# A change to a kernel

A Trainium2 kernel in Tile. Each change is traced through the code before it is run; then its result is given, and at the end why.

## The reference

~~~python
import numpy as np
def setup_inputs():
    B, N = 8, 2176
    return {
        "a": np.random.randn(B, N, N).astype(np.float32),
        "b": np.random.randn(B, N, N).astype(np.float32),
    }
def reference(a, b):
    prod = np.matmul(a, b)
    traces = np.diagonal(prod, axis1=1, axis2=2).sum(axis=-1)
    return traces.astype(np.float32)
import numpy as _np_drawn
_drawn = setup_inputs
def setup_inputs():
    _np_drawn.random.seed(228853995)
    return _drawn()
~~~

## The kernel

This version passes the check below.

~~~python
from contextlib import ExitStack
import concourse.bass as bass
import concourse.tile as tile
from concourse import mybir
from concourse._compat import with_exitstack
class Counted:
    def __init__(self, nc, name):
        self.sem, self.count = nc.alloc_semaphore(name), 0
    def by(self, ins, n=1):
        ins.then_inc(self.sem, n)
        self.count += n
        return self.count
@with_exitstack
def kernel_body(
    ctx: ExitStack,
    tc: tile.TileContext,
    a: bass.AP,
    b: bass.AP,
    out: bass.AP,
):
    nc = tc.nc
    P = 128
    BATCH, N, N2 = a.shape
    assert N == N2 and N % P == 0
    NT = N // P
    SIX, FIVE = 6, 5
    TWICE = 2 * SIX
    assert TWICE + FIVE == NT
    LAST = BATCH - 1
    bf16 = mybir.dt.bfloat16
    f32 = mybir.dt.float32
    MUL, ADD = mybir.AluOpType.mult, mybir.AluOpType.add
    SLOTS = 3
    HALF = 8 * P
    const = ctx.enter_context(tc.tile_pool(name="const", bufs=1))
    big = ctx.enter_context(tc.tile_pool(name="big", bufs=1))
    psum = ctx.enter_context(tc.tile_pool(name="psum", bufs=1, space=bass.MemoryType.PSUM))
    at = big.tile([P, NT, N], bf16, tag="at")
    a_six = big.tile([P, TWICE, N], bf16, tag="a_six")
    b_six = big.tile([P, TWICE, N], bf16, tag="b_six")
    five = big.tile([P, FIVE, N], bf16, tag="five")
    identity32 = const.tile([P, P], f32, tag="identity32")
    identity16 = const.tile([P, P], bf16, tag="identity16")
    ones = const.tile([P, 1], f32, tag="ones")
    sums = const.tile([P, 2 * LAST], f32, tag="sums")
    late = const.tile([P, 8], f32, tag="late")
    diagonal = const.tile([P, P], bf16, tag="diagonal")
    result = const.tile([P, BATCH], f32, tag="result")
    slots = [psum.tile([P, 8, P], f32, tag=f"aT{k}", name=f"aT{k}") for k in range(SLOTS)]
    trace_ps = psum.tile([P, P], f32, tag="trace")
    total = psum.tile([1, 2 * LAST + 1], f32, tag="total")
    groups = [(0, SIX), (SIX * P, SIX), (TWICE * P, FIVE)]
    def tiles_of(rows, start, m):
        words = rows.bitcast(f32)
        dst = at[:, :, start:start + P * m].rearrange("q v (p r) -> q v p r", r=m)
        pairs, singles = [], []
        for first, bm in groups:
            v = first // P
            if bm % 2 == 0:
                for t in range(bm // 2):
                    pairs.append((v + 2 * t, first // 2 + t, bm // 2))
            else:
                singles += [(v + r, first + r, bm) for r in range(bm)]
        for v, c0, step in pairs:
            yield (
                [(f32, r, words[:, r, c0:c0 + step * (P - 1) + 1:step]) for r in range(m)],
                dst[:, v:v + 2, :, :],
                lambda ps: ps[:, 0:m, :].bitcast(bf16).rearrange("q r (p s) -> q s p r", s=2),
            )
        each = 16 // m
        for at0 in range(0, len(singles), each):
            some = singles[at0:at0 + each]
            yield (
                [
                    (bf16, n * m + r, rows[:, r, c0:c0 + step * (P - 1) + 1:step])
                    for n, (_, c0, step) in enumerate(some) for r in range(m)
                ],
                dst[:, some[0][0]:some[0][0] + len(some), :, :],
                lambda ps, k=len(some): ps.bitcast(bf16).rearrange("q a b -> q (a b)")[
                    :, 0:k * m * P
                ].rearrange("q (n r p) -> q n p r", r=m, p=P),
            )
    six_tiles = [
        t for g in range(2)
        for t in tiles_of(a_six[:, g * SIX:(g + 1) * SIX, :], g * SIX * P, SIX)
    ]
    five_tiles = list(tiles_of(five, TWICE * P, FIVE))
    tiles = five_tiles + six_tiles
    EACH, HEAD = len(tiles), len(five_tiles)
    SECOND = HEAD + len(six_tiles) // 2
    on_vector = [n for n in range(EACH) if n % 4 == 3]
    on_scalar = [n for n in range(EACH) if n % 4 != 3]
    def flat(t):
        return t.rearrange("p r k -> p (r k)")
    def six(src):
        return src[0:TWICE * P, :].rearrange("(g p r) k -> p g (r k)", g=2, r=SIX)
    def rows_of(src, start, m, r0, r1):
        return src[start:start + P * m, :].rearrange("(p r) k -> p (r k)", r=m)[:, r0 * N:r1 * N]
    by_twos = "p (g r) k -> p g (r k)"
    def last_b(v):
        if v < TWICE:
            return b_six[:, v, :]
        return five[:, v - TWICE, :]
    class Piece:
        def __init__(self, v0, v1, lo=0, hi=N):
            self.v0, self.v1, self.lo, self.hi = v0, v1, lo, hi
            t, base = (b_six, 0) if v0 < TWICE else (five, TWICE)
            start, m = next((s, m) for s, m in groups if s <= v0 * P < s + m * P)
            r0, r1 = v0 - start // P, v1 - start // P
            assert r1 <= m and (v1 - v0 == 1 or (lo, hi) == (0, N))
            self.dst = flat(t[:, v0 - base:v1 - base, :])[:, lo:hi + (v1 - v0 - 1) * N]
            src = b[LAST, start:start + P * m, :].rearrange("(p r) k -> p (r k)", r=m)
            self.src = src[:, r0 * N + lo:(r1 - 1) * N + hi]
    pieces = [
        Piece(0, 6), Piece(6, 10), Piece(10, 12), Piece(12, 14), Piece(14, 15), Piece(15, 16),
        Piece(16, 17, 6 * P, N), Piece(16, 17, 2 * P, 6 * P), Piece(16, 17, 0, 2 * P),
    ]
    shares = [
        (0, N, 0), (0, N, 0), (0, 0, 7), (0, 0, 6), (0, N, 0), (HALF, N, 2),
        (6 * P, 11 * P, 0), (0, 0, 0), (0, 0, 0),
    ]
    with tc.tile_critical(no_gpsimd_drain=True) as section:
        def counted(name):
            return Counted(nc, name)
        first_row = counted("first_row")
        d_a6, d_a5, d_b6, d_b5 = (counted(f"load_{x}") for x in ("a6", "a5", "b6", "b5"))
        d_half = [counted(f"half{g}") for g in range(2)]
        d_late = [counted(f"late{n}") for n in range(len(pieces))]
        zeros, ready, cast = counted("zeros"), counted("ready"), counted("cast")
        moved, made = nc.alloc_semaphore("moved"), nc.alloc_semaphore("made")
        free = [nc.alloc_semaphore(f"free{k}") for k in range(SLOTS)]
        scalar_done, vector_done = counted("scalar_done"), counted("vector_done")
        product, early, added = counted("product"), counted("early"), counted("added")
        parts, summed, resulted = counted("parts"), counted("summed"), counted("resulted")
        stored, idle = counted("stored"), nc.alloc_semaphore("idle")
        sp = nc.sync
        words = flat(b_six[:, 0:2, :].bitcast(f32))
        first_row.by(sp.dma_start(out=words, in_=rows_of(a[0], TWICE * P, FIVE, 0, 1)), 16)
        gp = nc.gpsimd
        arrivals = []
        def fetch(count, dst, src, opens=0):
            reached = count.by(gp.dma_start(out=dst, in_=src), 16)
            if opens:
                arrivals.append((count.sem, reached, opens))
        for n in range(BATCH):
            if n == 0:
                fetch(d_a5, flat(five[:, 1:FIVE, :]), rows_of(a[0], TWICE * P, FIVE, 1, FIVE), 1)
            else:
                gp.wait_ge(product.sem, 2 * n - 1)
                fetch(d_a5, flat(five), rows_of(a[n], TWICE * P, FIVE, 0, FIVE), 1)
                gp.wait_ge(made, EACH * n)
            if n < LAST:
                fetch(d_a6, a_six.rearrange(by_twos, g=2), six(a[n]), 2)
            else:
                for g in range(2):
                    fetch(
                        d_half[g], flat(a_six[:, g * SIX:(g + 1) * SIX, :]),
                        rows_of(a[n], g * SIX * P, SIX, 0, SIX), 1,
                    )
            if n == 0:
                gp.wait_ge(zeros.sem, 2)
                for t in (identity32, identity16):
                    ready.by(gp.affine_select(
                        out=t, in_=t, compare_op=mybir.AluOpType.not_equal, fill=1.0, base=0,
                        pattern=[[-1, P]], channel_multiplier=1,
                    ))
            if n < LAST:
                gp.wait_ge(made, EACH * n + HEAD)
                fetch(d_b5, flat(five), rows_of(b[n], TWICE * P, FIVE, 0, FIVE))
                if n == 0:
                    gp.wait_ge(cast.sem, 2)
                else:
                    gp.wait_ge(product.sem, 2 * n)
                fetch(d_b6, b_six.rearrange(by_twos, g=2), six(b[n]))
                continue
            gp.wait_ge(product.sem, 2 * n)
            for k, piece in enumerate(pieces):
                if piece.v0 == TWICE:
                    gp.wait_ge(made, EACH * n + HEAD)
                fetch(d_late[k], piece.dst, piece.src)
        for _ in range(20):
            gp.sem_inc(idle)
        gp.drain()
        sp.wait_ge(cast.sem, 2)
        for sem, reached, opens in arrivals:
            sp.wait_ge(sem, reached)
            sp.sem_inc(moved, opens)
        pe = nc.tensor
        pe.wait_ge(ready.sem, 3)
        for k in range(SLOTS):
            pe.sem_inc(free[k])
        with pe.Fori(0, BATCH):
            for n, (moves, _, _) in enumerate(tiles):
                if n in (0, HEAD, SECOND):
                    pe.wait_ge(moved, 1).then_inc(moved, -1)
                ps = slots[n % SLOTS]
                pe.wait_ge(free[n % SLOTS], 1).then_inc(free[n % SLOTS], -1)
                for dtype, place, src in moves:
                    if dtype == f32:
                        last = pe.transpose(ps[:, place, :], src, identity32)
                    else:
                        ps16 = ps.bitcast(bf16).rearrange("q a b -> q (a b)")
                        last = pe.transpose(ps16[:, place * P:(place + 1) * P], src, identity16)
                last.then_inc(made, 1)
        pe.wait_ge(product.sem, 2 * LAST)
        early.by(pe.matmul(total[:, 0:2 * LAST], ones, sums, start=True, stop=True))
        pe.wait_ge(scalar_done.sem, BATCH)
        pe.wait_ge(vector_done.sem, BATCH)
        work = []
        for k, (piece, (lo, hi, more)) in enumerate(zip(pieces, shares)):
            mine = []
            for v in range(piece.v0, piece.v1):
                row = last_b(v)
                for c in range(piece.lo, piece.hi, P):
                    if not lo <= c < hi:
                        mine.append((k, at[:, v, c:c + P], row[:, c:c + P]))
            work += mine
            if more:
                x = at[:, piece.v1 - 1, :]
                work += [(k, x[:, 0:P], x[:, 0:4 * P])] * more
        waited, real = -1, [w for w in work if w[2].shape[-1] == P]
        for w in work:
            k, x, y = w
            if k != waited:
                pe.wait_ge(d_late[k].sem, 16)
                waited = k
            if y.shape[-1] == P:
                ins = pe.matmul(trace_ps, x, y, start=w is real[0], stop=w is real[-1])
            else:
                pe.matmul(slots[0][:, 0:4, :], x, y, start=True, stop=True)
        added.by(ins)
        middle = N // 2
        act = nc.scalar
        act.wait_ge(first_row.sem, 16)
        cast.by(act.copy(out=five[:, 0, :middle], in_=words[:, :middle]))
        for n in range(BATCH):
            for t in on_scalar:
                _, dst, view = tiles[t]
                if t == on_scalar[0] and n:
                    act.wait_ge(product.sem, 2 * n)
                act.wait_ge(made, EACH * n + t + 1)
                ins = act.copy(out=dst, in_=view(slots[t % SLOTS]))
                if t != on_scalar[-1]:
                    ins.then_inc(free[t % SLOTS], 1)
                else:
                    scalar_done.by(ins)
        dve = nc.vector
        ready.by(dve.memset(ones, 1.0))
        for t in (identity32, identity16):
            zeros.by(dve.memset(t, 0.0))
        dve.wait_ge(first_row.sem, 16)
        cast.by(dve.tensor_copy(out=five[:, 0, middle:], in_=words[:, middle:]))
        def multiply_reduce(x, y, acc, out=None):
            return dve.tensor_tensor_reduce(
                out=x if out is None else out, in0=x, in1=y, scale=1.0, scalar=0.0,
                op0=MUL, op1=ADD, accum_out=acc,
            )
        for n in range(BATCH):
            for t in on_vector:
                _, dst, view = tiles[t]
                if t == on_vector[0] and n:
                    dve.wait_ge(product.sem, 2 * n)
                dve.wait_ge(made, EACH * n + t + 1)
                ins = dve.tensor_copy(out=dst, in_=view(slots[t % SLOTS]))
                if t != on_vector[-1]:
                    ins.then_inc(free[t % SLOTS], 1)
                else:
                    vector_done.by(ins)
            dve.wait_ge(vector_done.sem, n + 1).then_inc(free[on_vector[-1] % SLOTS], 1)
            dve.wait_ge(scalar_done.sem, n + 1).then_inc(free[on_scalar[-1] % SLOTS], 1)
            if n == LAST:
                continue
            for k, (load, t, v0) in enumerate(((d_b5, five, TWICE), (d_b6, b_six, 0))):
                dve.wait_ge(load.sem, 16 * (n + 1))
                product.by(multiply_reduce(
                    flat(at[:, v0:v0 + t.shape[1], :]), flat(t), sums[:, 2 * n + k:2 * n + k + 1],
                ))
        dve.wait_ge(early.sem, 1)
        dve.reduce_sum(
            out=result[:1, 0:LAST],
            in_=total[:, 0:2 * LAST].rearrange("o (b n) -> o b n", n=2),
            axis=mybir.AxisListType.X,
        )
        cols = 0
        for k, (piece, (lo, hi, _)) in enumerate(zip(pieces, shares)):
            if hi > lo:
                dve.wait_ge(d_late[k].sem, 16)
                t, base = (b_six, 0) if piece.v0 < TWICE else (five, TWICE)
                if piece.v1 - piece.v0 > 1:
                    x = flat(at[:, piece.v0:piece.v1, :])
                    y = flat(t[:, piece.v0 - base:piece.v1 - base, :])
                else:
                    x, y = at[:, piece.v0, lo:hi], last_b(piece.v0)[:, lo:hi]
                parts.by(multiply_reduce(x, y, late[:, cols:cols + 1]))
                cols += 1
        dve.wait_ge(added.sem, 1)
        parts.by(multiply_reduce(identity32, trace_ps, late[:, cols:cols + 1], out=diagonal))
        cols += 1
        for c in range(cols):
            pe.wait_ge(parts.sem, c + 1)
            ins = pe.matmul(
                total[:, 2 * LAST:], ones, late[:, c:c + 1], start=c == 0, stop=c == cols - 1,
            )
        summed.by(ins)
        dve.wait_ge(summed.sem, 1)
        resulted.by(dve.tensor_copy(out=result[:1, LAST:], in_=total[:, 2 * LAST:]))
        sp.wait_ge(resulted.sem, 1)
        stored.by(sp.dma_start(
            out=out.rearrange("(a b) -> a b", a=1), in_=result[:1, :],
        ), 16)
    landed = gp.to_reg(16)
    awaited = gp.wait_ge(stored.sem, landed).then_inc(stored.sem, 1)
    tc.add_manual_dep(
        awaited.ins, section.name,
        mybir.DependencyInfo(mybir.DependencyClass.NoSync, mybir.DependencyReason.DATA),
    )
_INS = ['a', 'b']
_OUTS = [((8,), 'float32')]
def kernel(**inputs):
    import numpy as _np
    import concourse.bacc as _bacc
    import concourse.tile as _tile
    from concourse import mybir as _mybir
    from concourse.bass_utils import run_bass_kernel_spmd as _run
    nc = _bacc.Bacc("TRN2", target_bir_lowering=False, num_devices=1)
    arrays, args = {}, []
    for name in _INS:
        a = _np.ascontiguousarray(inputs[name])
        if a.dtype.kind in "iu":
            a = a.astype(_np.int64)
        arrays[f"in_{name}_dram"] = a
        args.append(nc.dram_tensor(f"in_{name}_dram", a.shape, _mybir.dt.from_np(a.dtype), kind="ExternalInput").ap())
    for i, (shape, dtype) in enumerate(_OUTS):
        dt = _mybir.dt.from_np(_np.dtype(dtype))
        args.append(nc.dram_tensor(f"out_{i}_dram", shape, dt, kind="ExternalOutput").ap())
    with _tile.TileContext(nc) as tc:
        kernel_body(tc, *args)
    r = _run(nc, [arrays], core_ids=[0])
    got = tuple(r.results[0][f"out_{i}_dram"] for i in range(len(_OUTS)))
    return got[0]
~~~

## The check

Each version is built for the chip and then run in the instruction-level simulator with its race detector on. The run must end, and the outputs must be finite and agree with the reference within bounds. A version can fail by a data race, a semaphore race, a deadlock, NaN or inf, wrong values, a read of memory that it has not written, or a refusal by the build. The simulator fills memory that was never written with NaN and refuses most reads of bytes that still belong to an earlier tile. Tile gives a tile its slot at its first write; tiles of one tag take their slots in the order in which the code first writes them, while other ready work may be reordered; a deadlock over slots is found when the kernel is built.

## Change 1, to the kernel above

~~~diff
--- before.py
+++ after.py
@@ -32,6 +32,7 @@
     MUL, ADD = mybir.AluOpType.mult, mybir.AluOpType.add
     SLOTS = 3
     HALF = 8 * P
+    UNEVEN, EDGE = LAST - 1, 6 * P
     const = ctx.enter_context(tc.tile_pool(name="const", bufs=1))
     big = ctx.enter_context(tc.tile_pool(name="big", bufs=1))
     psum = ctx.enter_context(tc.tile_pool(name="psum", bufs=1, space=bass.MemoryType.PSUM))
@@ -44,6 +45,7 @@
     ones = const.tile([P, 1], f32, tag="ones")
     sums = const.tile([P, 2 * LAST], f32, tag="sums")
     late = const.tile([P, 8], f32, tag="late")
+    spare = const.tile([P, 16 * 18], f32, tag="spare")
     diagonal = const.tile([P, P], bf16, tag="diagonal")
     result = const.tile([P, BATCH], f32, tag="result")
     slots = [psum.tile([P, 8, P], f32, tag=f"aT{k}", name=f"aT{k}") for k in range(SLOTS)]
@@ -125,6 +127,7 @@
         first_row = counted("first_row")
         d_a6, d_a5, d_b6, d_b5 = (counted(f"load_{x}") for x in ("a6", "a5", "b6", "b5"))
         d_half = [counted(f"half{g}") for g in range(2)]
+        d_edge, d_spare = counted("edge"), counted("spare")
         d_late = [counted(f"late{n}") for n in range(len(pieces))]
         zeros, ready, cast = counted("zeros"), counted("ready"), counted("cast")
         moved, made = nc.alloc_semaphore("moved"), nc.alloc_semaphore("made")
@@ -142,6 +145,16 @@
             reached = count.by(gp.dma_start(out=dst, in_=src), 16)
             if opens:
                 arrivals.append((count.sem, reached, opens))
+        def load_uneven(src):
+            rows = src[TWICE * P:, :].rearrange("(p r) k -> p (r k)", r=FIVE)
+            whole, dst = FIVE * N - EDGE, flat(five)
+            fetch(d_b5, dst[:, :whole], rows[:, :whole])
+            start = 0
+            for partitions in (8, 108, 12):
+                end = start + partitions
+                fetch(d_edge, dst[start:end, whole:], rows[start:end, whole:])
+                start = end
+            assert start == P
         for n in range(BATCH):
             if n == 0:
                 fetch(d_a5, flat(five[:, 1:FIVE, :]), rows_of(a[0], TWICE * P, FIVE, 1, FIVE), 1)
@@ -166,7 +179,10 @@
                     ))
             if n < LAST:
                 gp.wait_ge(made, EACH * n + HEAD)
-                fetch(d_b5, flat(five), rows_of(b[n], TWICE * P, FIVE, 0, FIVE))
+                if n == UNEVEN:
+                    load_uneven(b[n])
+                else:
+                    fetch(d_b5, flat(five), rows_of(b[n], TWICE * P, FIVE, 0, FIVE))
                 if n == 0:
                     gp.wait_ge(cast.sem, 2)
                 else:
@@ -182,9 +198,17 @@
             gp.sem_inc(idle)
         gp.drain()
         sp.wait_ge(cast.sem, 2)
-        for sem, reached, opens in arrivals:
+        for k, (sem, reached, opens) in enumerate(arrivals):
             sp.wait_ge(sem, reached)
             sp.sem_inc(moved, opens)
+            if k == 4:
+                at0 = 0
+                for n in (5, 6, 7):
+                    d_spare.by(sp.dma_start(
+                        out=spare[0:n, at0:at0 + 16 * n], in_=a[2, 0:n, 0:16 * n]
+                    ), 16)
+                    at0 += 16 * n
+        sp.wait_ge(d_spare.sem, d_spare.count)
         pe = nc.tensor
         pe.wait_ge(ready.sem, 3)
         for k in range(SLOTS):
@@ -272,6 +296,8 @@
                 continue
             for k, (load, t, v0) in enumerate(((d_b5, five, TWICE), (d_b6, b_six, 0))):
                 dve.wait_ge(load.sem, 16 * (n + 1))
+                if n == UNEVEN and load is d_b5:
+                    dve.wait_ge(d_edge.sem, d_edge.count)
                 product.by(multiply_reduce(
                     flat(at[:, v0:v0 + t.shape[1], :]), flat(t), sums[:, 2 * n + k:2 * n + k + 1],
                 ))
~~~

### Trace

1. The diff, hunk by hunk.
 - Constants: `UNEVEN, EDGE = LAST - 1, 6 * P` gives 6 and 768.
 - Pool: `spare`, [128, 288] f32, its own tag in `const`.
 - Semaphores: `edge` and `spare` are added.
 - `load_uneven`: one DMA on `d_b5` and three on `d_edge`, all into `five`.
 - Dispatch: batch 6 takes `load_uneven`; the others keep the single fetch.
 - SP: after arrival number 4, three DMAs go from `a[2]` into `spare`, with one wait at the loop's end.
 - Vector: in batch 6, an added wait on `d_edge` before the `five` product.

2. Space. `at` takes 17·2176·2 = 73,984 B per partition, `a_six` and `b_six` 52,224 each, `five` 21,760: 200,192 together. The constants add about 1.2 KB and `spare` 1,152, so about 202.5 KB stands against the roughly 208 KiB (212,992 B) that the Trainium skill's SBUF page leaves usable. About 10 KB remains.

3. Does `load_uneven` cover all of `five`? `rows` is [128, 10880] and `whole` is 5·2176 − 768 = 10,112. The first fetch writes columns 0..10111 on all 128 partitions. The edge fetches write columns 10112..10879 on partitions 0..7, 8..115 and 116..127, since 8 + 108 + 12 = 128 and the assert holds. Nothing is written twice and nothing is missed. The rearrangement `(p r) k -> p (r k)` with r=5 is that of `rows_of`, so each value lands where the single fetch put it.

4. Are these DMAs legal on their queue? They cast f32 to bf16 and `fetch` issues them from `gp`; the Trainium skill's DMA page ties a cast to the GpSimd path, so the engine fits. Starting at partitions 8 and 116 steps only dim 0. The inner run is contiguous, 10112 or 768 elements. `opens` is 0 for all four, so `arrivals` gains no entry and SP's `moved` sequence is unchanged.

5. Do the edge writes overtake a reader of the old `five`? Before them stands `gp.wait_ge(made, EACH * n + HEAD)`. Five singles at three per tile make HEAD = 2; each six group gives 6 pair tiles and 3 single tiles, so EACH = 2 + 18 = 20. In batch 6 the wait is 122: the five tiles of batch 6 have been transposed, `made` counting on the last transpose of each tile and PE completing in order. The earlier vector use of `five`, product 11 (batch 5), was awaited by `gp.wait_ge(product.sem, 2 * n - 1)` = 11 before a[6] loaded. All four DMAs follow both waits.

6. Does Vector read the edge only after it lands? In batch 6 it waits `d_b5` ≥ 16·7 = 112. `d_b5` has had one fetch per batch 0..6, and `load_uneven` contributes exactly one, so 112 is the full count. Then `dve.wait_ge(d_edge.sem, d_edge.count)`: the gp code is traced first, so count is 48. Three DMAs share one semaphore, and the hazard of a partial count met by a later transfer would exist at 16 or 32. At 48 every increment of every edge DMA is required, so only one set of increments can meet it. Uneven partition counts (8, 108, 12) may change how many engines move data, but each DMA still posts a total of 16.

7. Is `five` refilled too early afterwards? Batch 7's a[7] load waits `product` ≥ 13. Product 13 is the `five` product of batch 6, which itself followed the `d_edge` wait. The edge writes are thus ordered before the a[7] writes as well, through vector and gp. `product` and `d_a5` counts are untouched.

8. Arrivals run by hand: index 0 is a5 of batch 0, 1 is a6, 2 and 3 batch 1, 4 is a5 of batch 2, and so on; batch 7 adds a5 and two halves. At k == 4, after `sp.sem_inc(moved, opens)`, three SP DMAs are issued:
 - n=5: spare[0:5, 0:80] from a[2, 0:5, 0:80];
 - n=6: spare[0:6, 80:176] from a[2, 0:6, 0:96];
 - n=7: spare[0:7, 176:288] from a[2, 0:7, 0:112].
 Shapes match, and 80 + 96 + 112 = 288 is the tile width. Both sides are f32, so no cast is asked of the hardware path. Destinations are disjoint columns, and the source is an input that everyone only reads.

9. Can the small engine counts (5, 6, 7) spoil `d_spare`? The DMA page says the issuing sequencer writes the remaining 16 − k at once on this path, so an intermediate value proves nothing. The one wait is for `d_spare.count` = 48 at the end of the loop, reachable only with all three complete. No other wait reads this semaphore, and nothing reads `spare`, so its unwritten partitions are never exposed.

10. Deadlock: the spare DMAs wait on nothing and hold SP only while being issued; later `moved` increments follow in the same order. The wait for 48 precedes only `sp.wait_ge(resulted.sem, 1)` and the store, and depends on no other engine. On gp, four issues replace one with no wait between them. Vector's extra wait depends on gp DMAs issued before gp's next wait, `product` ≥ 12, already met by batch 5. No cycle forms.

11. `spare` serves as both a tile name and a semaphore name. One is a tile tag, the other the argument of `alloc_semaphore`; whether the builder shares a namespace between them is not shown by the printed lines. No line makes them meet.

12. Weighing: no fault is found in coverage, order, counts, space or dtype. The riskiest new access is vector's read of `five`'s last 768 columns in batch 6, closed by `dve.wait_ge(d_edge.sem, d_edge.count)` at 48. The forecast is a pass; the residual doubt is how the simulator treats several DMAs in flight on one semaphore.

Verdict before the run: it passes the check (chance of passing: 88 in 100).

### Result

The version passed the check.

## Why change 1 passed

A near version failed with a data race:

~~~text
RaceCondition: Single-core race (core 0)
WRITE(spare_73) without proper synchronization with prior op WRITE(spare_73) that updates spare to 16, but this WRITE only waited on spare >= 0. Both are SDMA packets (numbered per (queue, engine) ring, over the whole run, in the order their producers registered them): prior is packets on HWDGE queue of SP (qSPDynamicHW) engines 0,1,2,3,4 (#1 on engine 0); current is packets on HWDGE queue of SP (qSPDynamicHW) engines 0,1,2,3,4,5 (#2 on engine 0): same ring (engine 0), but no packet from #1 up to (not including) #2 carries DMB or WB, and a bit on the later packet itself orders nothing before i [cut]
[cut]
~~~

From that version to this one:

~~~diff
--- before.py
+++ after.py
@@ -46,5 +46,5 @@
     sums = const.tile([P, 2 * LAST], f32, tag="sums")
     late = const.tile([P, 8], f32, tag="late")
-    spare = const.tile([P, 16 * 7], f32, tag="spare")
+    spare = const.tile([P, 16 * 18], f32, tag="spare")
     diagonal = const.tile([P, P], bf16, tag="diagonal")
     result = const.tile([P, BATCH], f32, tag="result")
@@ -203,8 +203,10 @@
             sp.sem_inc(moved, opens)
             if k == 4:
+                at0 = 0
                 for n in (5, 6, 7):
                     d_spare.by(sp.dma_start(
-                        out=spare[0:n, 0:16 * n], in_=a[2, 0:n, 0:16 * n]
+                        out=spare[0:n, at0:at0 + 16 * n], in_=a[2, 0:n, 0:16 * n]
                     ), 16)
+                    at0 += 16 * n
         sp.wait_ge(d_spare.sem, d_spare.count)
         pe = nc.tensor
~~~

The place most easily broken is the burst of three `sp.dma_start` into `spare`, issued with no wait between them.

What keeps it right is `out=spare[0:n, at0:at0 + 16 * n]` with `at0 += 16 * n`. The column ranges are 0..79, 80..175 and 176..287. They are disjoint and fill the widened `16 * 18` = 288 columns.

The near version wrote `spare[0:n, 0:16 * n]`, so its first two writes shared partitions 0..4, columns 0..79. The message names that pair by engines: 0,1,2,3,4 for n = 5, then 0,1,2,3,4,5 for n = 6. The later write "only waited on spare >= 0", and sharing a ring did not order it.

The deciding rule is in the message and in the Trainium skill's DMA page: DMAs through the same engine or queue are not ordered in their writes, and a wait for the full completion count orders them. DMA writes through one queue to disjoint bytes need no order.

The edge pieces in `load_uneven` are sound likewise: partitions 0..7, 8..115 and 116..127, columns 10112..10879, with the bulk load below 10112. Vector waits for `d_b5` at 112 and `d_edge` at 48. Each is the full count of what was issued on it, so no partial count is trusted.

On a chip. No chip run of this version is shown, and a pass in the simulator leaves that open.

The trace in hindsight. The forecast was right. Step 8 decided it with "Destinations are disjoint columns"; steps 3, 6 and 9 close the edge pieces and the counts.

Step 5 is false. "HEAD = 2" leaves out the six pair tiles that `tiles_of` also yields for `five`: 6 + 2 = 8. "EACH = 2 + 18 = 20" should be 8 + 18 = 26, and "In batch 6 the wait is 122" should be 26·6 + 8 = 164. Its ordering conclusion stands with the right numbers.

Step 11 left the shared name `spare` open; the build accepted it. Step 12's doubt about several DMAs in flight on one semaphore is settled for the simulator by the pass. No step rested on left-out lines.

To carry over. When a change issues several DMAs on one queue with only a final wait, check that their destination ranges are disjoint and that the wait asks for the full summed count, since the queue does not order their writes.
